# A change to a kernel

A Trainium2 kernel in raw Bass. Each change is traced through the code before it is run; then its result is given, and at the end why.

## The inputs

From the reference program:

~~~python
D_MODEL = 1024
BATCH = 1
SEQ = 512
DEPTH = 2
RET_HEADS = 4
RET_DK = 128
RET_DV = 128
RET_CHUNK = 128
ROPE_BASE = 10000.0
GDN_HEADS = 4
GDN_DK = 128
GDN_DV = 128
GDN_CHUNK = 64
SHORT_CONV = 4
RET_WIDTH = RET_HEADS * RET_DV
GDN_WIDTH = GDN_HEADS * GDN_DV
MIX0_OUT = RET_WIDTH + GDN_WIDTH
MIX0_SPLITS = (RET_HEADS * RET_DK, RET_HEADS * RET_DK, RET_WIDTH, RET_WIDTH,
               GDN_HEADS * GDN_DK, GDN_HEADS * GDN_DK, GDN_WIDTH, GDN_WIDTH,
               GDN_HEADS, GDN_HEADS)
MIX0_IN = sum(MIX0_SPLITS)
D_RNN = D_MODEL
LRU_BLOCKS = 8
LRU_BLOCK = D_RNN // LRU_BLOCKS
LRU_CONV = 4
LRU_C = 8.0
D_FF = ((8 * D_MODEL // 3 + 127) // 128) * 128
FFN_CONV = 3
EPS = 1e-6
N_EVEN = (DEPTH + 1) // 2
N_ODD = DEPTH // 2
HEAD_DIM = 64
SB_HEADS = 8
SWA_HEADS = 8
SWA_KV_HEADS = 2
WINDOW = 128
BLOCK = 128
D_FF_2 = 4 * D_MODEL
ROPE_THETA = 10000.0
NORM_EPS = 1e-6
N_BRANCHES = 2
SB_WIDTH = SB_HEADS * HEAD_DIM
SWA_Q_WIDTH = SWA_HEADS * HEAD_DIM
def setup_inputs(seed=0):
    out = dict(first_inputs(seed))
    for name, value in second_inputs(seed + 1).items():
        if name != "x":
            out[name + "_2"] = value
    return out
def setup_inputs(seed=0):
    import zlib
    import numpy as np
    out = dict(_drawn_inputs(seed))
    spreads = {}
    factors = {'gdn_out_gain': 4.845,
     'lru_b_a': 8.0,
     'lru_b_x': 8.0,
     'ffn_conv_b': 4.536,
     'mix_norm_g_2': 4.674,
     'q_norm_g_2': 8.0,
     'k_norm_g_2': 8.0,
     'sinks_2': 8.0}
    for name, (base, spread) in spreads.items():
        noise = np.random.default_rng([zlib.crc32(name.encode()), seed]).standard_normal(out[name].shape)
        drawn = base * np.exp(spread * noise) if base else spread * noise
        out[name] = __import__('jax').numpy.asarray(drawn.astype(out[name].dtype))
    for name, factor in factors.items():
        out[name] = (out[name] * factor).astype(out[name].dtype)
    return out
~~~

## The kernel

This version passes the check below. Parts that the changes do not touch are left out, as marked.

~~~python
import numpy as np
import concourse.bass as bass
import concourse.mybir as mybir
F32 = mybir.dt.float32
F32R = mybir.dt.float32r
BF16 = mybir.dt.bfloat16
ALU = mybir.AluOpType
# ... lines 8 to 13 stand in the diff
TC = T // P
HEADS = 4
DK = 128
FF_TILES = 22
LRU_TILES = 8
LAYERS2 = 2
MLP_GROUPS = 4
EPS = 1e-6
NEG = -1e30
LEVELS = 7
RAW = 4
SPLIT = 3
AHEAD = 2
# ... lines 27 to 33 left out
KEYS = 4 * T - 6 * P
LRU_ORDER = [("lru_x", m) for m in range(6)] + [("lru_ax", 0), ("lru_x", 6), ("lru_x", 7)]
LRU_ORDER += [("lru_gate", 0), ("lru_gate", 1), ("lru_ax", 1)] + [("lru_gate", m) for m in range(2, LRU_TILES)]
def vector_layout():
    cols, at = {}, 0
    for name, n in (("norm_mix", 2 * KT), ("norm_ffn", 2 * KT), ("norm_final", KT),
                    ("gdn_conv", 4 * 12), ("gdn_gain", 1), ("a_log", HEADS), ("dt_bias", HEADS),
                    ("lru_conv", 4 * 8), ("lru_conv_b", 8), ("lru_b_a", 8), ("lru_b_x", 8),
                    ("lru_lambda", 8), ("ffn_conv", 2 * 3 * 44), ("ffn_conv_b", 2 * 44),
                    ("mix_norm2", 3 * KT), ("mlp_norm2", 2 * KT), ("q_gain2", 2), ("k_gain2", 2),
                    ("sinks2", 2 * 8)):
        cols[name] = at
        at += n
# ... lines 47 to 53 stand in the diff
    CON[_n] = (NCON, _w)
    NCON += _w
NSMALL = 3 * P
PAIRS = 4
def beside_pairs(layer):
    merges = [("merge", layer, m, gate) for m in range(KEPT_GATES) for gate in range(2)]
    units = [("pair", layer, 0, 3)] + [("pair", layer, 1, n) for n in (3, 0, 1, 2)]
    units += [("pair", layer, 2, n) for n in (0, 3, 1, 2)] + merges[:1]
    return units + [("pair", layer, 3, n) for n in (0, 3, 1, 2)] + merges[1:]
def unit_order():
    units = [("ba",)] + [("mix", hd, n) for hd in range(HEADS) for n in range(8)]
    units += [("mix_out", n) for n in range(KT)]
    def ffn(layer):
# ... lines 67 to 109 left out
    def mark(self, *event):
        self.n += 1
        self.plan[event] = self.n
        return self.sem, 1
    def at(self, *event):
        return self.sem, self.plan.get(event, 1)
    def now(self):
        return self.sem, self.n
# ... lines 118 to 120 left out
    def mark(self):
        return self.sem, 1
    def at(self, u):
        return self.sem, u + 1
class Arena:
    def __init__(self, nc, name, base):
        self.nc, self.name, self.at = nc, name, base
    def take(self, name, shape, dt=F32):
        size = int(np.prod(shape[1:])) * (2 if dt == BF16 else 4)
        t = self.nc.alloc_sbuf_tensor_at(f"{name}_{self.name}", shape, dt, offset=self.at)
        self.at += -(-size // 32) * 32
        return t
class Kernel:
    def __init__(self, nc, plans, wstream, w_vec, w_con, xT, out):
        self.nc = nc
        self.wstream, self.w_vec, self.w_con, self.xT, self.out = wstream, w_vec, w_con, xT, out
        self.pe_done = Done(nc.alloc_semaphore("pe_done"), plans.setdefault("pe", {}))
        self.act_done = Done(nc.alloc_semaphore("act_done"), plans.setdefault("act", {}))
        self.dve_done = Done(nc.alloc_semaphore("dve_done"), plans.setdefault("dve", {}))
        self.pool_done = Done(nc.alloc_semaphore("pool_done"), plans.setdefault("pool", {}))
# ... lines 141 to 170 left out
        self.eps_col = sbuf("eps_col", [P, 1])
        self.rstd = sbuf("rstd", [P, T])
        self.scale = sbuf("scale", [P, T])
        self.base = arena.at
        self.lru_g = Arena(nc, "k", gates_at).take("lru_g", [P, KT, T])
        self.bank = [nc.alloc_psum_tensor(f"bank{b}", [P, T], F32) for b in range(8)]
        self.ident, self.ones, self.halves = (self.con[:, CON[n][0]:CON[n][0] + P] for n in ("ident", "ones", "halves"))
    def vcol(self, name, i=0, n=1):
        at = VEC[name] + i
        return self.vec[:, at:at + n]
    def const(self, name):
        at, w = CON[name]
        return self.w_con[:, at:at + w]
# ... lines 184 to 190 stand in the diff
    k.mpad = [take(f"pad{j}", [P, T + 3]) for j in range(3)]
    k.gate_d = take("gate_d", [P, T])
    k.land_r = [take(f"land_r{j}", [P, T]) for j in range(4)]
    k.mq, k.mk, k.mv = [[take(f"{n}{j}", [P, T]) for j in range(2)] for n in ("q", "k", "v")]
    k.vt_r = take("vt_r", [P, TC, P])
    k.pj = take("pj", [P, KEYS])
    k.mg, k.mrot, k.k_sq = [take(n, [P, T]) for n in ("g", "rot", "k_sq")]
# ... lines 198 to 204 stand in the diff
    k.mix_lands += [k.land_r[n][:] for n in (2, 0, 1, 3)]
def ffn_memory(k, arena):
    return ([arena.take(f"fpad{j}", [P, T + 2]) for j in range(2)], [arena.take(f"cv{j}", [P, T]) for j in range(2)])
def lru_memory(k):
    take = Arena(k.nc, "lru", k.base).take
    k.lpad = [take(f"pad{j}", [P, T + 3]) for j in range(2)]
    k.xr, k.rr, k.aa = take("xr", [P, LRU_TILES, T]), take("rr", [P, LRU_TILES, T]), take("aa", [P, LRU_TILES, T])
    k.aa2, k.th = take("aa2", [P, 2, T]), take("th", [P, 2, T])
    k.ii = take("ii", [P, 2, T])
    k.c8, k.half_b = take("c8", [P, 3, LRU_TILES]), take("half_b", [P, 2, LRU_TILES])
def attention_memory(k):
    arena = Arena(k.nc, "att", k.base)
    take = arena.take
# ... lines 218 to 225 left out
    arena.at = shared
# ... lines 227 to 233 left out
    k.rot = Arena(k.nc, "att", k.ssum_at).take("rot", [P, T])
# ... lines 235 to 238 left out
    arena.at = shared
    k.g_t = take("g_t", [P, 2, 2, T])
    k.m_hi, k.m_lo = take("m_hi", [P, KT, T], F32R), take("m_lo", [P, KT, T], F32R)
    arena.at = shared
# ... lines 243 to 250 left out
        self.units, self.piece, self.at = list(units), piece, 0
# ... lines 252 to 281 left out
def layer_tasks(stick, window, *fills):
    tasks = [(stick, STICK_SLOTS, 0, STICK_SLOTS / WINDOW_SLOTS), (window, WINDOW_SLOTS, 0, 1)]
    for fill, lag in fills:
        parts = len(fill.units) * PARTS
        tasks.append((filling(fill, parts), parts, lag / parts, (parts + lag) / parts))
# ... lines 287 to 291 left out
    b, at = ((2, 0), (3, 0), (5, 0), (5, 2 * P))[j]
# ... lines 293 to 297 left out
def row_tile(g):
    return TC - 1 - g % TC
def z_view(k, half, i):
    return k.bank[2 + half][:, 0:seen_keys(i)]
def wq_sums(k):
    return k.bank[7][:, 0:2 * TC].rearrange("p (n h) -> p n h", n=TC)
def part_of(y, m, part):
    return y[:, m + 4, part * 2 * P:part * 2 * P + 2 * P]
SQUARES_AT, SUMS_AT = 16, 18
def norm_slot(m, at):
    return at - 10 if m == 0 else at - PAIR_SLOTS
def ch(x, c):
# ... lines 310 to 315 stand in the diff
    pe, bank = k.nc.tensor, k.bank
    act_done, dve_done, unit_done, lo_done = k.act_done, k.dve_done, k.unit_done, k.lo_done
    mark = k.pe_done.mark
    emptied = {}
    def product(dst, slot, b, rh, rl, start, stop):
        wh = k.w_hi[:, slot, b * P:b * P + P]
        wl = k.w_lo[:, slot, b * P:b * P + P]
        pe.matmul(dst, wh, rh, start=start, stop=False)
        pe.matmul(dst, wh, rl, start=False, stop=False)
        return pe.matmul(dst, wl, rh, start=False, stop=stop)
    def blocks(u, b, ks, xh, xl, K, made=None):
        if ks[0] == 0:
# ... lines 328 to 366 left out
    def sum_squares(dst, src, stage):
        pe.wait_ge(*(k.pool_done if stage == ("ffn", 0) else dve_done).at("ssum", stage, KT - 1))
# ... lines 369 to 392 left out
    for c in range(TC):
        mm = pe.transpose(ch(bank[3], c), ch(k.mrot, c), k.ident)
# ... lines 395 to 398 left out
    g2 = k.col["g"][:].rearrange("p h c -> p (h c)")
    pe.matmul(bank[6][:, 0:HEADS * TC], k.tri_le[:], g2, start=True, stop=True)
# ... lines 401 to 410 left out
    def mixer_head(hd, fill):
# ... lines 412 to 416 left out
        for c in range(TC):
            mm = pe.matmul(ch(bank[5], c), k.col["g"][:, hd, c:c + 1].to_broadcast([P, P]), k.tri_le[:], start=True, stop=True)
        mm.then_inc(*mark("g_cols", hd))
        pe.wait_ge(*act_done.at("beta"))
        for c in range(TC):
            mm = pe.matmul(ch(bank[6], c), k.col["beta"][:, hd, c:c + 1].to_broadcast([P, P]), k.ident, start=True, stop=True)
# ... lines 423 to 428 left out
        for c in range(TC):
            pe.matmul(ch(bank[4], c), ch(mk, c), ch(mk, c), start=True, stop=True)
            mm = pe.transpose(ch(bank[3], c), ch(mk, c), k.ident)
        mm.then_inc(*mark("kk", hd))
        pe.wait_ge(*dve_done.at("fill", UNIT["mix", hd, 4]))
        if hd > 0:
            pe.wait_ge(*act_done.at("o_root", hd - 1))
        for c in range(TC):
            mm = pe.transpose(ch(bank[2], c), ch(v_r, c), k.ident)
        mm.then_inc(*mark("vr_t", hd))
        fill.part(share[1])
        pe.wait_ge(*dve_done.at("q_unit", hd))
        pe.wait_ge(*act_done.at("expg", hd))
        for c in range(TC):
            mm = pe.matmul(ch(bank[5], c), ch(mk, c), ch(mq, c), start=True, stop=True)
# ... lines 444 to 457 stand in the diff
                             3: dve_done.at("attn", hd)}[j])
                if j == 0:
                    pe.wait_ge(*act_done.at("vr_t", hd))
                pe.matmul(ret_scores(k, j), k_r[:, j * P:j * P + P], q_r[:, j * P:T],
                          start=True, stop=True).then_inc(*mark("score", hd, j))
            if following and lev == LEVELS - 1:
                norm_sums(hd + 1, "k")
            fill.part(share[3])
# ... lines 466 to 478 stand in the diff
                for c in range(TC):
                    mm = pe.transpose(ch(bank[3], c), ch(mv, c), k.ident)
# ... lines 481 to 486 stand in the diff
            mm = pe.matmul(ch(bank[5], c), ch(k.kb, c), ch(k.invT, c), start=True, stop=True)
        mm.then_inc(*mark("uw", hd))
        for c in range(TC):
            fill.part()
            pe.wait_ge(*act_done.at("wt", hd))
            pe.wait_ge(*dve_done.at("state", hd, c))
            pe.matmul(bank[6][:, 0:P], ch(mk, c), k.state[:], start=True, stop=True).then_inc(*mark("ws", hd, c))
            if c == 0 and following:
                pe.wait_ge(*act_done.at("k_root", hd + 1))
            pe.matmul(ch(bank[7], c), k.state[:], ch(mq, c), start=True, stop=False)
            if c == 0:
                if following:
# ... lines 499 to 507 left out
            pe.matmul(bank[4][:, 0:P], ch(k.kt, c), k.vnew[:], start=True, stop=True).then_inc(*mark("kv", hd, c))
            pe.matmul(ch(bank[7], c), k.vnew[:], ch(k.dec, c), start=False, stop=True).then_inc(*mark("o", hd, c))
# ... lines 510 to 533 left out
    for hd in range(HEADS):
# ... lines 535 to 573 left out
    def lru_ax(half, four):
# ... lines 575 to 577 left out
        for n in range(4 * four, 4 * four + 4):
            m = half * 4 + n // 2
            pe.wait_ge(*k.pool_done.at("lru_xr", m))
# ... lines 581 to 609 left out
    def stick(layer):
        def values(pair):
# ... lines 612 to 614 left out
            for c in range(TC):
                mm = pe.transpose(ch(bank[4], c), ch(k.lands[2], c), k.ident)
            mm.then_inc(*mark("v_t", layer, pair))
        def logits(g):
# ... lines 619 to 626 left out
            for half in range(2):
                pe.matmul(ch(z_view(k, half, i), i), k.id_b[:], k.mask_b[:, 0:P], start=False,
                          stop=True).then_inc(*mark("z", layer, g, half))
        def turned(g, half):
            pe.wait_ge(*k.pool_done.at("stick_w", layer, g, half))
            if half == 0:
                pe.wait_ge(*(act_done.at("stick_wT", layer, g - 1, 0) if g % TC else act_done.at("vt", layer, g // TC)))
            for s in range(row_tile(g) + 1):
                mm = pe.transpose(ch(turned_bank(k, half), s), ch(k.stick_w[:, half], s), k.ident)
            mm.then_inc(*mark("stick_wT", layer, g, half))
        def output(g):
# ... lines 638 to 641 left out
            for s in range(i + 1):
                for half in range(2):
                    r = slice(half * 64, half * 64 + 64)
                    mm = pe.matmul(bank[5][r, i * P:i * P + P], k.vt[:, g // TC % 2, s, r], ch(k.stick_wT[:, half], s), start=s == 0,
# ... lines 646 to 664 left out
    def window(layer):
        def sums(m):
# ... lines 667 to 669 left out
            for n in range(TC):
                mm = pe.matmul(wq_sums(k)[:, n, :], ch(k.sq, n), k.halves[:, 0:P:64], start=True, stop=True)
            mm.then_inc(*mark("wq_sum", layer, m))
        def scores(m, part):
# ... lines 674 to 681 left out
            masks = k.mask_b[:, 3 * P:5 * P].rearrange("p (o s) -> p o s", o=1).to_broadcast([P, 2, 2 * P])
# ... lines 683 to 693 left out
        def turned(m, part):
            pe.wait_ge(*dve_done.at("probs", layer, m, part))
            for half in range(2):
                for j in range(4):
                    mm = pe.transpose(ch(bank[6 + half], j), ch(k.p_t[:, half], j), k.ident)
            mm.then_inc(*mark("pT", layer, m, part))
        def output(m, part):
# ... lines 701 to 703 left out
            for at, (key, first, last, to) in enumerate(blocks):
                for half in range(2):
                    r = slice(half * 64, half * 64 + 64)
# ... lines 707 to 722 left out
    def attention(layer):
# ... lines 724 to 731 left out
        for c in range(TC):
            mm = pe.transpose(ch(bank[7], c), ch(k.wo, c), k.ident)
# ... lines 734 to 769 left out
def act_program(k):
    act, bank, vcol = k.nc.scalar, k.bank, k.vcol
    pe_done, act_done, dve_done, unit_done = k.pe_done, k.act_done, k.dve_done, k.unit_done
    hi_done, mark, now = k.hi_done, act_done.mark, act_done.now
    def w_split():
# ... lines 775 to 780 left out
        act.activation(k.w_hi[:, u % SPLIT, :], k.raw[:, u % RAW, :], ACT.Copy).then_inc(*hi_done.mark())
# ... lines 782 to 794 left out
    def summing(stage):
        return k.pool_done if stage == ("ffn", 0) else dve_done
    def next_x(stage, m, gain, both_gains=False):
        act.activation(k.x_hi[:, m, :], k.h[:, m, :], ACT.Copy, scale=gain).then_inc(*mark("x_hi", stage, m))
# ... lines 799 to 832 left out
    def taps(hd, j):
# ... lines 834 to 837 left out
        if (hd, j) != (0, CONV_ORDER[0]):
            act.wait_ge(*k.pool_done.at("conv", *((hd, 1) if j == 0 else (hd, 0) if j == 2 else (hd - 1, 2))))
        act.activation(dst[:], k.mpad[j][:, 3:], ACT.Copy, scale=vcol("gdn_conv", w0 + 3)).then_inc(*mark())
        for s in range(3):
            act.activation(k.taps[s], k.mpad[j][:, s:s + T], ACT.Copy,
# ... lines 843 to 850 left out
    act.activation(k.col["beta"][:].rearrange("p h c -> p c h"), by_tile(bank[3])[:, :, 0:HEADS],
# ... lines 852 to 863 left out
    act.activation(k.col["egl"][:], bank[7][:, 0:HEADS * TC].rearrange("p (h c) -> p h c", h=HEADS),
                   ACT.Exp).then_inc(*mark())
    act.activation(k.col["kscale"][:], k.col["gc"][:], ACT.Exp).then_inc(*mark())
    act.activation(k.col["tail"][:], k.col["tail"][:], ACT.Exp).then_inc(*mark("tail"))
    def silu(hd, which):
        j, x = {"q": (0, k.mq), "k": (1, k.mk), "v": (2, k.mv)}[which]
        x = x[hd % 2][:]
        act.wait_ge(*k.pool_done.at("conv", hd, j))
# ... lines 872 to 886 left out
    def mixer_head(hd, fill):
# ... lines 888 to 890 left out
        at = CON["ret_decay"][0] + hd * T
        act.dma_start(k.decay[:], k.w_con[:, at:at + T]).then_inc(k.decay_loaded, 16)
        act.wait_ge(*dve_done.at("dec_log", hd))
        act.activation(k.dec[:], k.dec[:], ACT.Exp).then_inc(*mark("dec", hd))
        act.activation(k.expg[:], bank[5][:], ACT.Exp).then_inc(*mark("expg", hd))
        fill.part(share[0])
        act.wait_ge(*dve_done.at("fill", UNIT["mix", hd, 7]))
        act.activation(k.mg[:], k.gate_d[:], ACT.Silu).then_inc(*mark("gate", hd))
        act.activation(k.land_r[3][:], k.land_r[3][:], ACT.Silu).then_inc(*mark("gate_r", hd))
        act.wait_ge(*pe_done.at("vr_t", hd))
        act.activation(k.vt_r[:], by_tile(bank[2]), ACT.Copy).then_inc(*mark("vr_t", hd))
        fill.part(share[1])
# ... lines 903 to 909 stand in the diff
            if following and lev in (3, 4, 5):
                silu(hd + 1, "kqv"[lev - 3])
            if lev == 5:
                ln_exp_tables()
            if following and lev == LEVELS - 1:
                norm_root(hd + 1, "k")
            fill.part(share[4])
        act.wait_ge(*pe_done.at("uw", hd))
        act.activation(k.mv[hd % 2][:], bank[4][:], ACT.Copy).then_inc(*mark("us", hd))
        act.activation(k.mk[hd % 2][:], bank[5][:], ACT.Copy).then_inc(*mark("wt", hd))
        for c in range(TC):
            fill.part()
            if c == 0:
# ... lines 923 to 926 left out
                act.activation(k.mrot[:], bank[2][:], ACT.Copy).then_inc(*mark("ret", hd))
# ... lines 928 to 936 left out
        act.activation(k.y_hi[:, hd, :], k.mrot[:], ACT.Copy).then_inc(*mark("mix_y", hd))
        act.wait_ge(*dve_done.at("o", hd))
        act.activation(k.y_hi[:, hd + HEADS, :], k.mv[hd % 2][:], ACT.Copy).then_inc(*mark("mix_y", hd + HEADS))
        fill.rest()
    for hd in range(HEADS):
# ... lines 942 to 949 left out
    def conv_ffn(layer, next_stage, next_gain, next_at):
        norm(("ffn", layer))
        pad, cv = k.ffn_mem[layer]
        for first, n in FF_GROUPS:
            for i in range(first, first + n):
# ... lines 955 to 967 left out
                act.activation(k.y_hi[:, i - first, :], cv[1][:], ACT.Copy).then_inc(*mark("ffn_y", layer, i))
# ... lines 969 to 984 left out
    def lru_x_hi(m):
        act.wait_ge(*dve_done.at("lru_conv", m))
        act.activation(k.y_hi[:, m, :], k.xr[:, m, :], ACT.Copy).then_inc(*mark("lru_xr", m))
# ... lines 988 to 1028 left out
    def lru_y(m):
        act.wait_ge(*dve_done.at("lru_out", m))
        act.activation(k.y_hi[:, m, :], k.xr[:, m, :], ACT.Copy).then_inc(*mark("lru_y", m))
# ... lines 1032 to 1083 left out
    for dst, name in ((k.masks[:, 0:P], "sb_mask"), (k.masks[:, P:4 * P], "swa_mask"), (k.cos64[:], "cos64"), (k.sin64[:], "sin64")):
# ... lines 1085 to 1092 left out
    def stick(layer):
        sigmoid_tables()
        for g in range(ROWS + 2):
            if g > 1 and (g - 1) % TC == 0:
                pair = (g - 1) // TC - 1
                act.wait_ge(*pe_done.at("att_o", layer, g - 2))
                act.activation(k.y_hi[:, pair, :], bank[5][:], ACT.Copy).then_inc(*mark("att_y", layer, pair))
            yield
            for half in range(2):
                if 1 <= g <= ROWS:
# ... lines 1103 to 1106 left out
                    act.activation(k.stick_wT[:, half, 0:seen], turned_bank(k, half)[:, 0:seen],
                                   ACT.Copy).then_inc(*mark("stick_wT", layer, g - 1, half))
                yield
            if g % TC == 0 and g < ROWS:
                pair = g // TC
                act.wait_ge(*pe_done.at("v_t", layer, pair))
                act.activation(k.vt[:, pair % 2], by_tile(bank[4]), ACT.Copy).then_inc(*mark("vt", layer, pair))
# ... lines 1114 to 1126 left out
    def window(layer):
# ... lines 1128 to 1138 left out
        def mean(m):
            act.wait_ge(*pe_done.at("wq_sum", layer, m))
            act.activation(k.rq[:, m % 2], wq_sums(k), ACT.Copy, scale=1.0 / 64).then_inc(*mark("wq_mean", layer, m))
# ... lines 1142 to 1144 left out
        for slot in window_slots():
            for m, at in slot:
# ... lines 1147 to 1150 left out
                for part in range(2):
# ... lines 1152 to 1159 left out
                    if at == PART_AT[part] + 6:
                        act.wait_ge(*pe_done.at("pT", layer, m, part))
                        for half in range(2):
                            act.activation(k.pT[:, half, :], bank[6 + half][:], ACT.Copy).then_inc(*mark("pT", layer, m, part))
                    if at == PART_AT[part] + 9:
                        act.wait_ge(*pe_done.at("wo", layer, m, part))
                        act.activation(part_of(k.y_hi, m, part), bank[6][:, 0:2 * P],
                                       ACT.Copy).then_inc(*mark("part_y", layer, m, part))
            yield
    def attention(layer):
# ... lines 1170 to 1176 left out
        act.activation(k.wvt[:], by_tile(bank[7]), ACT.Copy).then_inc(*mark("wvt", layer))
# ... lines 1178 to 1184 left out
    def merge(layer):
        for m in range(KT):
# ... lines 1187 to 1198 left out
            act.activation(k.m_hi[:, m, :], g[:, 0, :], ACT.Copy).then_inc(*mark("merged_hi", layer, m))
    for layer in range(LAYERS2):
# ... lines 1201 to 1204 left out
        for g in range(MLP_GROUPS):
            for i in range(KT):
# ... lines 1207 to 1212 left out
                act.activation(k.y_hi[:, i, :], k.rel[:, j, :], ACT.Copy).then_inc(*mark("mlp_y", layer, g, i))
# ... lines 1214 to 1222 left out
def dve_program(k):
    dve, bank, vcol = k.nc.vector, k.bank, k.vcol
    pe_done, act_done, dve_done, unit_done = k.pe_done, k.act_done, k.dve_done, k.unit_done
    mark, now = dve_done.mark, dve_done.now
    def w_low():
# ... lines 1228 to 1231 left out
        dve.tensor_tensor(k.w_lo[:, u % SPLIT, :], k.raw[:, u % RAW, :], k.w_hi[:, u % SPLIT, :].bitcast(F32),
                          ALU.subtract).then_inc(*k.lo_done.mark())
        k.next_lo += 1
    def next_x(stage, m, gain, both_gains=False):
        dve.wait_ge(*act_done.at("x_hi", stage, m))
        dve.scalar_tensor_tensor(k.x_lo[:, m, :], k.h[:, m, :], gain, k.x_hi[:, m, :].bitcast(F32), ALU.mult,
                                 ALU.subtract).then_inc(*mark("x", stage, m))
# ... lines 1239 to 1274 left out
        u, hd, n = UNIT[name], name[1], name[2]
# ... lines 1276 to 1287 left out
    scaled(k.mrot[:], bank[BANK["ba",]][:], "ba")
# ... lines 1289 to 1296 left out
    for c in range(TC):
        dve.tensor_tensor(k.t8[0][:, c, :], ch(bank[3], c)[:, HEADS:2 * HEADS], vcol("dt_bias", 0, HEADS),
# ... lines 1299 to 1302 left out
    for c in range(TC):
        dve.scalar_tensor_tensor(k.col["g"][:, :, c], k.t8[2][:, c, :], -1.0, k.neg_a[:], ALU.mult,
                                 ALU.mult).then_inc(*mark("g"))
    first.part(8)
    gl_ps = bank[7][:, 0:HEADS * TC].rearrange("p (h c) -> p h c", h=HEADS)
    gc_ps = bank[6][:, 0:HEADS * TC].rearrange("p (h c) -> p h c", h=HEADS)
    dve.wait_ge(*pe_done.at("g_sums"))
    dve.tensor_copy(k.col["gc"][:], gc_ps).then_inc(*mark())
    dve.wait_ge(*now())
    dve.tensor_tensor(k.col["tail"][:], gl_ps, k.col["gc"][:], ALU.subtract).then_inc(*mark("tail"))
    dve.wait_ge(*act_done.at("tail"))
    dve.tensor_tensor(k.col["kscale"][:], k.col["kscale"][:], k.col["beta"][:], ALU.mult).then_inc(*mark())
    first.part(8)
    dve.wait_ge(k.mix_loaded, 64)
    def scaled_tiles(dst, src, name, hd, *event):
# ... lines 1318 to 1323 stand in the diff
        dve.wait_ge(*act_done.at(which + "_root", hd))
        if which == "k":
            x = k.mk[hd % 2][:]
            dve.tensor_tensor(x, x, k.k_sq[:], ALU.mult).then_inc(*mark("k_unit", hd))
        else:
            x = k.mq[hd % 2][:]
            dve.scalar_tensor_tensor(x, x, DK ** -0.5, k.q_sq, ALU.mult, ALU.mult).then_inc(*mark("q_unit", hd))
    norm_unit(0, "k")
    norm_unit(0, "q")
    first.rest()
    def rope(x, rot, hd):
        dve.wait_ge(*now())
        dve.tensor_tensor(rot[0:64, :], x[64:128, :], k.sin128[64:128, :], ALU.mult).then_inc(*mark())
        dve.wait_ge(*now())
        dve.tensor_tensor(rot[64:128, :], x[0:64, :], k.sin128[0:64, :], ALU.mult).then_inc(*mark())
        dve.wait_ge(*now())
        dve.tensor_tensor(x[:], x[:], k.cos128[:], ALU.mult).then_inc(*mark())
        dve.wait_ge(*now())
        dve.tensor_tensor(x[:], x[:], rot[:], ALU.add).then_inc(*mark("rope", hd))
    def mixer_head(hd, fill):
# ... lines 1344 to 1350 stand in the diff
                              ALU.min).then_inc(*mark("dec_log", hd))
        fill.part(share[0])
        dve.wait_ge(*act_done.at("dec", hd))
        dve.wait_ge(*pe_done.at("beta_cols", hd))
        dve.tensor_tensor(big_u[:], k.dec[:], bank[6][:], ALU.mult).then_inc(*mark())
# ... lines 1356 to 1371 stand in the diff
            if not later:
# ... lines 1373 to 1381 stand in the diff
                scaled_tiles(k.kb, bank[3][:], "kscale", hd)
                scaled_tiles(k.kt, bank[3][:], "tail", hd, "kt", hd)
            for j in {5: (0, 1), 6: (2, 3)}.get(lev, ()):
                dve.wait_ge(*pe_done.at("score", hd, j))
                dve.wait_ge(k.decay_loaded, 16 * (hd + 1))
                if following and j == 0:
                    dve.wait_ge(*k.pool_done.at("conv", hd + 1, 2))
                dve.tensor_tensor(k.pj[:, KEY_AT[j]:KEY_AT[j] + T - j * P], ret_scores(k, j), k.decay[:, 0:T - j * P],
                                  ALU.mult).then_inc(*mark("pj", hd, j))
            if lev in (2, 3):
                rope((q_r, k_r)[lev - 2], rot, hd)
            if lev == 4:
# ... lines 1394 to 1399 left out
        for c in range(TC):
            dve.wait_ge(*act_done.at("us", hd))
            dve.wait_ge(*pe_done.at("ws", hd, c))
            dve.tensor_tensor(k.vnew[:], ch(us, c), bank[6][:, 0:P], ALU.subtract).then_inc(*mark("vnew", hd, c))
            dve.wait_ge(*pe_done.at("kv", hd, c))
            dve.scalar_tensor_tensor(k.state[:], k.state[:], k.col["egl"][:, hd, c:c + 1], bank[4][:, 0:P], ALU.mult,
# ... lines 1406 to 1410 left out
            if c == 2:
                dve.wait_ge(*act_done.at("ret_root", hd))
                dve.tensor_tensor(rot[:], rot[:], k.rstd[:], ALU.mult).then_inc(*mark("ret_scaled", hd))
            if c == 3:
                dve.wait_ge(*dve_done.at("ret_scaled", hd))
                dve.tensor_tensor(rot[:], rot[:], g_r[:], ALU.mult).then_inc(*mark("ret", hd))
# ... lines 1417 to 1424 left out
        dve.tensor_tensor(us[:], us[:], k.mg[:], ALU.mult).then_inc(*mark("o", hd))
        dve.wait_ge(*act_done.at("mix_y", hd))
        dve.tensor_tensor(k.y_lo[:, hd, :], rot[:], k.y_hi[:, hd, :].bitcast(F32),
                          ALU.subtract).then_inc(*mark("mix_y", hd))
        dve.wait_ge(*act_done.at("mix_y", hd + HEADS))
        dve.tensor_tensor(k.y_lo[:, hd + HEADS, :], us[:], k.y_hi[:, hd + HEADS, :].bitcast(F32),
                          ALU.subtract).then_inc(*mark("mix_y", hd + HEADS))
        fill.rest()
    def mix_out_piece(n, name, at):
        m, third = divmod(n * PARTS + at, 3)
        if third == 2:
            dve.wait_ge(*(unit_done.at(UNIT[name]) if at == PARTS - 1 else pe_done.at("mix_begun", m)))
# ... lines 1437 to 1442 stand in the diff
        else:
            mixer_head(hd, Fill([("mix_out", n) for n in range(6)], mix_out_piece))
    for m in range(KT):
        u = UNIT["mix_out", 6 + m // 4]
        dve.wait_ge(*(unit_done.at(u) if m % 4 == 3 else pe_done.at("mix_late", m)))
        dve.wait_ge(*dve_done.at("mix_begun", m))
        dve.tensor_tensor(k.h[:, m, :], k.h[:, m, :], bank[LATE_BANK[m]][:], ALU.add).then_inc(*mark("mix_added", m))
        if m > 0:
            next_x(("ffn", 0), m - 1, vcol("norm_ffn", m - 1))
        if m in (2, 5):
            w_low()
    next_x(("ffn", 0), KT - 1, vcol("norm_ffn", KT - 1))
    def conv_ffn(layer, next_stage, next_gain, next_at):
# ... lines 1456 to 1459 left out
        for first, n in FF_GROUPS:
            for i in range(first, first + n):
# ... lines 1462 to 1476 left out
                dve.tensor_tensor(k.y_lo[:, i - first, :], cv[1][:], k.y_hi[:, i - first, :].bitcast(F32),
                                  ALU.subtract).then_inc(*mark("ffn_y", layer, i))
# ... lines 1479 to 1506 left out
    def lru_ix(first):
        for m in range(first, first + 2):
            dve.wait_ge(*act_done.at("lru_ri", 2 * m + 1))
            dve.wait_ge(*k.pool_done.at("lru_xr", m))
# ... lines 1511 to 1527 left out
    def lru_y(m):
# ... lines 1529 to 1532 left out
        for n in range(m, m + 2):
            dve.wait_ge(*act_done.at("lru_y", n))
            dve.tensor_tensor(k.y_lo[:, n, :], k.xr[:, n, :], k.y_hi[:, n, :].bitcast(F32),
                              ALU.subtract).then_inc(*mark("lru_y", n))
# ... lines 1537 to 1585 left out
    dve.tensor_copy(k.id_b[:], k.ident).then_inc(*mark())
# ... lines 1587 to 1601 left out
        at = (layer, pair)
# ... lines 1603 to 1605 left out
    def stick(layer):
        def scan(g, half):
            seen = seen_keys(row_tile(g))
            dve.wait_ge(*act_done.at("stick_keep", layer, g, half))
            if g > 0:
                dve.wait_ge(*k.pool_done.at("stick_w", layer, g - 1, half))
            dve.tensor_tensor_scan(k.kept[:, half, T - seen:T][:, ::-1], k.keep[:, half, 0:seen][:, ::-1],
                                   k.zeros[:, 0:1].to_broadcast([P, seen]), 1.0, ALU.mult,
                                   ALU.add).then_inc(*mark("kept", layer, g, half))
        for g in range(ROWS + 2):
# ... lines 1616 to 1620 left out
            if g > 1 and (g - 1) % TC == 0:
                pair = (g - 1) // TC - 1
                dve.wait_ge(*act_done.at("att_y", layer, pair))
                dve.tensor_tensor(k.y_lo[:, pair, :], bank[5][:], k.y_hi[:, pair, :].bitcast(F32),
                                  ALU.subtract).then_inc(*mark("att_y", layer, pair))
# ... lines 1626 to 1632 left out
    def rope(dst, rot, *event):
        for a in range(0, P, 64):
            lo, hi = slice(a, a + 32), slice(a + 32, a + 64)
            for to, by in ((lo, hi), (hi, lo)):
                dve.wait_ge(*now())
                dve.tensor_tensor(rot[to, :], dst[by, :], k.sin64[by, :], ALU.mult).then_inc(*mark())
# ... lines 1639 to 1643 left out
        dve.tensor_tensor(dst[:], dst[:], rot[:], ALU.add).then_inc(*mark(*event))
        yield
    def keys(layer):
# ... lines 1647 to 1650 left out
        for _ in rope(k.wk, k.rot):
# ... lines 1652 to 1654 left out
    def window(layer):
        def queries(m):
# ... lines 1657 to 1659 left out
            yield from rope(k.wq, k.rot, "wq", layer, m)
        def sinks(m):
            at = VEC["sinks2"] + layer * 8 + m
            return k.vec[:, at:at + 5:4].rearrange("p (h o) -> p h o", o=1).to_broadcast([P, 2, 2])
# ... lines 1664 to 1682 left out
        for slot in window_slots():
            for m, at in slot:
                if at == (6 if m == 0 else 1):
                    turning = queries(m)
                for part in range(2):
# ... lines 1688 to 1697 left out
                    if at == PART_AT[part] + 10:
                        dve.wait_ge(*act_done.at("part_y", layer, m, part))
                        mm = dve.tensor_tensor(part_of(k.y_lo, m, part), bank[6][:, 0:2 * P],
                                               part_of(k.y_hi, m, part).bitcast(F32), ALU.subtract)
# ... lines 1702 to 1740 left out
    def merge(layer):
        for m in range(KT):
# ... lines 1743 to 1757 left out
            dve.tensor_tensor(k.m_lo[:, m, :], g[:, 0, :], k.m_hi[:, m, :].bitcast(F32),
                              ALU.subtract).then_inc(*mark("merged_lo", layer, m))
    for layer in range(LAYERS2):
# ... lines 1761 to 1764 left out
        for g in range(MLP_GROUPS):
            for i in range(KT):
# ... lines 1767 to 1772 left out
                dve.tensor_tensor(k.y_lo[:, i, :], k.rel[:, j, :], k.y_hi[:, i, :].bitcast(F32),
                                  ALU.subtract).then_inc(*mark("mlp_y", layer, g, i))
# ... lines 1775 to 1779 left out
def sp_program(k):
    sp = k.nc.sync
    def unit(u):
# ... lines 1783 to 1785 left out
    unit(0)
    tile_of_x(1)
    unit(1)
# ... lines 1789 to 1791 left out
    unit(2)
    sp.dma_start(k.vec[:, KT:], k.w_vec[:, KT:]).then_inc(k.vec_loaded, 16)
    unit(3)
    for dst, name in ((k.tri_le, "tri_le"), (k.cos128, "cos128"), (k.sin128, "sin128"), (k.levels, "levels")):
        sp.dma_start(dst[:], k.const(name)).then_inc(k.mix_loaded, 16)
    for u in range(RAW, N_UNITS):
        sp.wait_ge(*k.lo_done.at(u - RAW))
        unit(u)
def pool_program(k):
    pool, pe_done, dve_done, mark, now = k.nc.gpsimd, k.pe_done, k.dve_done, k.pool_done.mark, k.pool_done.now
    def conv(hd, j, sums=range(3)):
        dst = (k.mq, k.mk, k.mv)[j][hd % 2]
        pool.wait_ge(*k.act_done.at("taps", hd, j))
        for s in sums:
            pool.wait_ge(*now())
            pool.tensor_tensor(dst[:], dst[:], k.taps[s], ALU.add).then_inc(*mark("conv", hd, j))
    def mask(hd, lev):
# ... lines 1809 to 1822 stand in the diff
                conv(hd + 1, CONV_ORDER[2], range(2) if lev == 4 else range(2, 3))
    stage = ("ffn", 0)
    for m in range(1, KT):
        pool.wait_ge(*k.act_done.at("h_sq", stage, m))
        if m > 1:
            pool.wait_ge(*k.pool_done.at("ssum", stage, m - 1))
        pool.tensor_tensor(k.ssum[:], k.ssum[:], k.sq2[:, m % 2, :], ALU.add).then_inc(*mark("ssum", stage, m))
    for m in range(LRU_TILES):
        pool.wait_ge(*k.act_done.at("lru_xr", m))
        pool.tensor_tensor(k.y_lo[:, m, :], k.xr[:, m, :], k.y_hi[:, m, :].bitcast(F32),
                           ALU.subtract).then_inc(*mark("lru_xr", m))
    for layer in range(LAYERS2):
# ... lines 1835 to 1854 left out
def column_blocks(w):
    K, M = w.shape
    u = w.reshape(K // P, P, M // P, P).transpose(2, 1, 0, 3).reshape(M // P, P, K)
    return u if K == UW else np.concatenate([u, np.zeros((M // P, P, UW - K), w.dtype)], axis=2)
def unit_arrays(a):
    units = {}
    w = a["ret_gdn_w_in"][0][:, 4096:]
    units["ba",] = column_blocks(np.concatenate([w, np.zeros((D, P - w.shape[1]), w.dtype)], axis=1))[0]
    w = column_blocks(a["ret_gdn_w_in"][0][:, :4096])
    for hd in range(HEADS):
# ... lines 1865 to 1868 left out
    for n in range(KT):
        units["mix_out", n] = np.concatenate(blocks[n * KT:n * KT + KT], axis=1)
# ... lines 1871 to 1881 left out
    for half in range(2):
        units["lru_ax", half] = np.concatenate([x[0][n] for n in range(half * 4, half * 4 + 4)
# ... lines 1884 to 1887 left out
    for layer in range(LAYERS2):
        w_in = a["w_in_2"][layer]
        w = column_blocks(np.concatenate([w_in[:, :1536], w_in[:, 1536:2048][:, order], w_in[:, 2048:]], axis=1))
        both = column_blocks(np.concatenate([a["w_branch_sb_2"][layer], a["w_branch_swa_2"][layer][order]], axis=0))
# ... lines 1892 to 1908 left out
def pack_stream(a):
    units = unit_arrays(a)
    return np.stack([units[name] for name in ORDER])
def pack_vectors(a):
    def cols(x):
        x = np.asarray(x)
# ... lines 1915 to 1917 left out
    def spread(x):
        return np.broadcast_to(np.asarray(x).reshape(1, -1), (P, np.asarray(x).size))
    def twice(x):
        return np.concatenate([x.T, x.T], axis=0)
    parts = [("norm_mix", cols(a["norm_mix"])), ("norm_ffn", cols(a["norm_ffn"])),
# ... lines 1923 to 1926 left out
             ("lru_b_x", cols(a["lru_b_x"])), ("lru_lambda", cols(a["lru_lambda"])),
             ("ffn_conv", np.concatenate([taps(a["ffn_conv_w"][n]) for n in range(2)], axis=1)),
             ("ffn_conv_b", cols(a["ffn_conv_b"])), ("mix_norm2", cols(a["mix_norm_g_2"])),
             ("mlp_norm2", cols(a["mlp_norm_g_2"])), ("q_gain2", twice(a["q_norm_g_2"])),
             ("k_gain2", twice(a["k_norm_g_2"])), ("sinks2", spread(a["sinks_2"]))]
    packed = np.zeros((P, NVEC), np.float32)
    for name, x in parts:
        packed[:, VEC[name]:VEC[name] + x.shape[1]] = x
    return packed
def constants():
    r = np.arange(P)
    j, i = r[:, None], r[None, :]
# ... lines 1939 to 1947 stand in the diff
    pos = np.arange(T, dtype=np.float32)
    f = (np.float32(10000.0) ** (-np.arange(64, dtype=np.float32) / np.float32(64))).astype(np.float32)
    ang = (pos[:, None] * f[None, :]).astype(np.float32).astype(np.float64).T
    c["cos128"] = np.concatenate([np.cos(ang)] * 2, axis=0)
    c["sin128"] = np.concatenate([np.sin(ang), -np.sin(ang)], axis=0)
    f = (1.0 / (np.float32(10000.0) ** (np.arange(0, 64, 2, dtype=np.float32) / np.float32(64)))).astype(np.float32)
    ang = (pos[:, None] * f[None, :]).astype(np.float32).astype(np.float64).T
    c["cos64"] = np.concatenate([np.cos(ang)] * 4, axis=0)
    c["sin64"] = np.concatenate([np.sin(ang), -np.sin(ang)] * 2, axis=0)
    rel = np.arange(T)[None, :] - np.arange(P)[:, None]
    d = []
    for hd in range(HEADS):
        lg = np.log1p(-np.exp2(-5.0 - hd))
        d.append(np.where(rel >= 0, np.exp(lg * np.maximum(rel, 0)) * DK ** -0.5, 0.0))
    c["ret_decay"] = np.concatenate(d, axis=1)
    return np.concatenate([np.asarray(c[n], np.float32) for n, _ in CONST_W], axis=1)
def host_arrays(inputs):
    a = {k: np.asarray(v) for k, v in inputs.items()}
    return {
# ... lines 1967 to 1969 left out
        "xT": np.ascontiguousarray(a["x"][0].T.reshape(KT, P, T).transpose(1, 0, 2)),
    }
def kernel(**inputs):
# ... lines 1973 to 1976 left out
    args = [nc.dram_tensor(name, x.shape, F32, kind="ExternalInput").ap() for name, x in arrays.items()]
    args.append(nc.dram_tensor("outT", (P, KT, T), F32, kind="ExternalOutput").ap())
    build(bacc.Bacc("TRN2", target_bir_lowering=False, num_devices=1), nc, *args)
    r = run_bass_kernel_spmd(nc, [arrays], core_ids=[0])
    return np.ascontiguousarray(r.results[0]["outT"].transpose(1, 0, 2).reshape(D, T).T.reshape(1, T, D))
~~~

## The check

Each version is built for the chip and then run in the instruction-level simulator with its race detector on. The run must end, and the outputs must be finite and agree with the reference within bounds. A version can fail by a data race, a semaphore race, a deadlock, NaN or inf, wrong values, a read of memory that it has not written, or a refusal by the build. The simulator fills memory that was never written with NaN and refuses most reads of bytes that still belong to an earlier tile.

## Change 1, to the kernel above

~~~diff
--- before.py
+++ after.py
@@ -8,6 +8,7 @@
 ACT = mybir.ActivationFunctionType
 AX = mybir.AxisListType
 P = 128
+HALF = P // 2
 T = 512
 D = 1024
 KT = D // P
@@ -47,7 +48,7 @@
     return cols, at
 VEC, NVEC = vector_layout()
 CONST_W = (("ident", P), ("ones", P), ("halves", P), ("tri_le", P),
-           ("levels", LEVELS * P), ("sb_mask", P), ("swa_mask", 3 * P), ("cos128", T), ("sin128", T),
+           ("levels", LEVELS * HALF), ("sb_mask", P), ("swa_mask", 3 * P), ("cos128", T), ("sin128", T),
            ("cos64", T), ("sin64", T), ("ret_decay", HEADS * T))
 CON, NCON = {}, 0
 for _n, _w in CONST_W:
@@ -184,7 +185,7 @@
 def mixer_memory(k):
     take = Arena(k.nc, "mix", k.base).take
     k.cos128, k.sin128, k.decay = take("cos", [P, T]), take("sin", [P, T]), take("decay", [P, T])
-    k.tri_le, k.levels = take("tri_le", [P, P]), take("levels", [P, LEVELS, P])
+    k.tri_le, k.levels = take("tri_le", [P, P]), take("levels", [P, LEVELS, HALF])
     k.col = {n: take(n, [P, HEADS, TC]) for n in ("beta", "g", "gc", "egl", "tail", "kscale")}
     k.t8 = [take(f"t8{i}", [P, TC, HEADS]) for i in range(3)]
     k.neg_a = take("neg_a", [P, HEADS])
@@ -198,7 +199,8 @@
     k.q_sq = k.sq2[:, 1, :]
     k.taps = [take("tap", [P, T])[:], k.pj[:, 0:T], k.pj[:, T:2 * T]]
     k.dec, k.decb, k.expg = [take(n, [P, T]) for n in ("dec", "decb", "expg")]
-    k.um, k.xs, k.inv, k.invT = [take(n, [P, T]) for n in ("um", "xs", "inv", "invT")]
+    k.invT = take("invT", [P, T])
+    k.decd, k.um, k.xs, k.inv, k.invTd = [take(n, [P, TC * HALF]) for n in ("decd", "um", "xs", "inv", "invTd")]
     k.kb, k.kt = [take(n, [P, T]) for n in ("kb", "kt")]
     k.state, k.vnew = take("state", [P, P]), take("vnew", [P, P])
     k.mix_lands = [k.mpad[1][:, 3:], k.mpad[0][:, 3:], k.mpad[2][:, 3:], k.gate_d[:]]
@@ -310,6 +312,14 @@
     return x[:, c * P:c * P + P]
 def head_rows(half):
     return slice(half * 64, half * 64 + 64)
+def half_rows(b):
+    return slice(b * HALF, b * HALF + HALF)
+def block(x, b, c):
+    return x[half_rows(b), c * HALF:c * HALF + HALF]
+def diagonal(x, b):
+    return by_tile(x)[half_rows(b), :, half_rows(b)]
+def by_block(x):
+    return x[:, 0:TC * HALF].rearrange("p (c i) -> p c i", c=TC)
 def by_tile(x):
     return x[:].rearrange("p (c i) -> p c i", c=TC)
 def pe_program(k):
@@ -444,14 +454,21 @@
         mm.then_inc(*mark("qk", hd))
         pe.wait_ge(*dve_done.at("um", hd, 0))
         for c in range(TC):
-            mm = pe.transpose(ch(bank[6], c), ch(k.um, c), k.ident)
+            for b in range(2):
+                mm = pe.matmul(block(bank[6], b, c), block(k.um, b, c), k.ident[half_rows(b), half_rows(b)], start=True, stop=True)
         mm.then_inc(*mark("um_t", hd))
         fill.part(share[2])
         for lev in range(1, LEVELS):
-            pe.wait_ge(*k.pool_done.at("um", hd, lev))
+            if lev < LEVELS - 1:
+                pe.wait_ge(*k.pool_done.at("um", hd, lev))
             pe.wait_ge(*dve_done.at("inv", hd, lev - 1))
             for c in range(TC):
-                mm = pe.matmul(ch(bank[4], c), ch(k.um, c), ch(k.inv, c), start=True, stop=True)
+                if lev < LEVELS - 1:
+                    for b in range(2):
+                        mm = pe.matmul(block(bank[4], b, c), block(k.um, b, c), block(k.inv, b, c), start=True, stop=True)
+                else:
+                    mm = pe.matmul(block(bank[4], 1, c), k.decb[half_rows(0), c * P + HALF:c * P + P], block(k.inv, 0, c),
+                                   start=True, stop=True)
             mm.then_inc(*mark("xs", hd, lev))
             for j in {5: (0, 1), 6: (2, 3)}.get(lev, ()):
                 pe.wait_ge(*{0: dve_done.at("rope", hd), 1: dve_done.at("vb", hd), 2: dve_done.at("attn", hd),
@@ -466,13 +483,18 @@
             pe.wait_ge(*act_done.at("xs", hd, lev))
             pe.wait_ge(*dve_done.at("invT", hd, lev - 1))
             for c in range(TC):
-                mm = pe.matmul(ch(bank[6], c), ch(k.xs, c), ch(k.invT, c), start=True, stop=True)
+                if lev < LEVELS - 1:
+                    for b in range(2):
+                        mm = pe.matmul(block(bank[6], b, c), block(k.xs, b, c), block(k.invTd, b, c), start=True, stop=True)
+                else:
+                    mm = pe.matmul(block(bank[6], 0, c), block(k.xs, 1, c), block(k.invTd, 1, c), start=True, stop=True)
             mm.then_inc(*mark("invT", hd, lev))
             if lev < LEVELS - 1:
                 if lev == 1:
                     pe.wait_ge(*(dve_done.at("o", hd - 1) if hd > 0 else act_done.at("k_root", hd)))
                 for c in range(TC):
-                    mm = pe.matmul(ch(bank[7], c), ch(k.invT, c), ch(k.xs, c), start=True, stop=True)
+                    for b in range(2):
+                        mm = pe.matmul(block(bank[7], b, c), block(k.invTd, b, c), block(k.xs, b, c), start=True, stop=True)
                 mm.then_inc(*mark("inv", hd, lev))
             if lev == 2:
                 pe.wait_ge(*dve_done.at("kt", hd))
@@ -481,6 +503,7 @@
                 mm.then_inc(*mark("v_t", hd))
             fill.part(share[4])
         pe.wait_ge(*dve_done.at("invT", hd, LEVELS - 1))
+        pe.wait_ge(*k.pool_done.at("diagonal", hd))
         pe.wait_ge(*dve_done.at("pj", hd, 3))
         for c in range(TC):
             pe.matmul(ch(bank[4], c), ch(k.invT, c), ch(k.expg, c), start=True, stop=True)
@@ -903,7 +926,8 @@
         fill.part(share[2])
         for lev in range(1, LEVELS):
             act.wait_ge(*pe_done.at("xs", hd, lev))
-            act.activation(k.xs[:], bank[4][:], ACT.Copy).then_inc(*mark("xs", hd, lev))
+            r = slice(0, P) if lev < LEVELS - 1 else half_rows(1)
+            act.activation(k.xs[r, :], bank[4][r, 0:TC * HALF], ACT.Copy).then_inc(*mark("xs", hd, lev))
             fill.part(share[3])
             if following and lev < 4:
                 taps(hd + 1, CONV_ORDER[lev - 1])
@@ -1318,6 +1342,10 @@
         for c in range(TC):
             dve.tensor_scalar(ch(dst, c), src if src.shape[-1] == P else ch(src, c), k.col[name][:, hd, c:c + 1], None,
                               ALU.mult).then_inc(*mark(*event))
+    def every_block(x):
+        return x.to_broadcast([P, TC, HALF])
+    def above(x):
+        return by_tile(x)[half_rows(0), :, half_rows(1)]
     def every_tile(x):
         return x.to_broadcast([P, TC, P])
     def norm_unit(hd, which):
@@ -1344,7 +1372,8 @@
         share, following = head_shares(hd), hd + 1 < HEADS
         mk, mq, us = k.mk[hd % 2], k.mq[hd % 2], k.mv[hd % 2]
         q_r, k_r, g_r = k.land_r[0], k.land_r[1], k.land_r[3]
-        big_u, um, inv, invT, rot = k.decb, k.um, k.inv, k.invT, k.mrot
+        big_u, um, inv, invT, rot = k.decb, k.um, k.inv, k.invTd, k.mrot
+        unit = every_block(k.levels[:, LEVELS - 1:LEVELS, :])
         dve.wait_ge(*pe_done.at("g_cols", hd))
         for c in range(TC):
             dve.tensor_scalar(ch(k.dec, c), ch(bank[5], c), k.col["gc"][:, hd, c:c + 1], 0.0, ALU.subtract,
@@ -1356,16 +1385,16 @@
         dve.wait_ge(*now())
         dve.tensor_tensor(by_tile(k.dec), by_tile(k.dec), every_tile(k.tri_le[:, None, :]), ALU.mult).then_inc(*mark())
         dve.wait_ge(*pe_done.at("kk", hd))
-        dve.tensor_tensor(big_u[:], bank[4][:], big_u[:], ALU.mult).then_inc(*mark())
+        for b in range(2):
+            dve.tensor_tensor(by_block(k.decd)[half_rows(b)], diagonal(bank[4], b), diagonal(big_u, b), ALU.mult).then_inc(*mark())
         dve.wait_ge(*now())
-        dve.tensor_tensor(by_tile(um), by_tile(big_u), every_tile(k.levels[:, 0:1, :]), ALU.mult).then_inc(*mark("um", hd, 0))
+        dve.tensor_tensor(by_block(um), by_block(k.decd), every_block(k.levels[:, 0:1, :]), ALU.mult).then_inc(*mark("um", hd, 0))
         dve.wait_ge(*now())
-        dve.tensor_tensor(by_tile(invT), every_tile(k.ident[:, None, :]), by_tile(um),
-                          ALU.subtract).then_inc(*mark("invT", hd, 0))
+        dve.tensor_tensor(by_block(invT), unit, by_block(um), ALU.subtract).then_inc(*mark("invT", hd, 0))
+        dve.tensor_tensor(above(big_u), above(bank[4]), above(big_u), ALU.mult).then_inc(*mark("above", hd))
         fill.part(share[1])
         dve.wait_ge(*pe_done.at("um_t", hd))
-        dve.tensor_tensor(by_tile(inv), every_tile(k.ident[:, None, :]), by_tile(bank[6]),
-                          ALU.subtract).then_inc(*mark("inv", hd, 0))
+        dve.tensor_tensor(by_block(inv), unit, by_block(bank[6]), ALU.subtract).then_inc(*mark("inv", hd, 0))
         fill.part(share[2])
         for lev in range(1, LEVELS):
             later = following and lev == LEVELS - 1
@@ -1373,9 +1402,13 @@
                 fill.part(share[3])
             if lev < LEVELS - 1:
                 dve.wait_ge(*pe_done.at("inv", hd, lev))
-                dve.tensor_tensor(inv[:], inv[:], bank[7][:], ALU.subtract).then_inc(*mark("inv", hd, lev))
+                dve.tensor_tensor(inv[:], inv[:], bank[7][:, 0:TC * HALF], ALU.subtract).then_inc(*mark("inv", hd, lev))
             dve.wait_ge(*pe_done.at("invT", hd, lev))
-            dve.tensor_tensor(invT[:], invT[:], bank[6][:], ALU.subtract).then_inc(*mark("invT", hd, lev))
+            if lev < LEVELS - 1:
+                dve.tensor_tensor(invT[:], invT[:], bank[6][:, 0:TC * HALF], ALU.subtract).then_inc(*mark("invT", hd, lev))
+            else:
+                dve.tensor_scalar(above(k.invT), by_block(bank[6])[half_rows(0)], -1.0, None,
+                                  ALU.mult).then_inc(*mark("invT", hd, lev))
             if lev == 1:
                 dve.wait_ge(*pe_done.at("qk", hd))
                 dve.tensor_tensor(k.dec[:], bank[5][:], k.dec[:], ALU.mult).then_inc(*mark("attn", hd))
@@ -1437,6 +1470,7 @@
             dve.tensor_tensor(k.h[:, m, :], k.h[:, m, :], bank[m % 2][:], ALU.add).then_inc(*mark("mix_begun", m))
         if at == PARTS - 1:
             w_low()
+    dve.memset(by_tile(k.invT)[half_rows(1), :, half_rows(0)], 0.0).then_inc(*mark())
     for hd in range(HEADS):
         if hd + 1 < HEADS:
             mixer_head(hd, Fill([("mix", hd + 1, n) for n in range(8)], fill_piece))
@@ -1809,14 +1843,24 @@
         pool.wait_ge(*(pe_done.at("xs", hd, lev - 1) if lev > 1 else pe_done.at("um_t", hd)))
         if lev == 1:
             pool.wait_ge(*dve_done.at("invT", hd, 0))
-        pool.tensor_tensor(by_tile(k.um), by_tile(k.decb), k.levels[:, lev:lev + 1, :].to_broadcast([P, TC, P]),
+        pool.tensor_tensor(by_block(k.um), by_block(k.decd), k.levels[:, lev:lev + 1, :].to_broadcast([P, TC, HALF]),
                            ALU.mult).then_inc(*mark("um", hd, lev))
+    def diagonals(hd):
+        pool.wait_ge(*dve_done.at("invT", hd, LEVELS - 2))
+        if hd > 0:
+            pool.wait_ge(*pe_done.at("uw", hd - 1))
+        for b in range(2):
+            pool.wait_ge(*now())
+            pool.tensor_copy(diagonal(k.invT, b), by_block(k.invTd)[half_rows(b)]).then_inc(*mark("diagonal", hd))
     for j in CONV_ORDER:
         conv(0, j)
     for hd in range(HEADS):
         mask(hd, 1)
         for lev in range(2, LEVELS):
-            mask(hd, lev)
+            if lev < LEVELS - 1:
+                mask(hd, lev)
+            else:
+                diagonals(hd)
             if hd + 1 < HEADS and lev < 4:
                 conv(hd + 1, CONV_ORDER[lev - 2])
             elif hd + 1 < HEADS and lev < 6:
@@ -1939,9 +1983,11 @@
     c = {"ident": np.eye(P), "ones": np.ones((P, P)), "halves": (j // 64 == i // 64),
          "tri_le": j <= i}
     lev = []
-    for n in range(LEVELS):
+    col, row = np.arange(HALF)[None, :], r[:, None] % HALF
+    for n in range(LEVELS - 1):
         s = 1 << n
-        lev.append((j // (2 * s) == i // (2 * s)) & (j % (2 * s) < s) & (i % (2 * s) >= s))
+        lev.append((row // (2 * s) == col // (2 * s)) & (row % (2 * s) < s) & (col % (2 * s) >= s))
+    lev.append(row == col)
     c["levels"] = np.concatenate(lev, axis=1)
     c["sb_mask"] = np.where(i < j, 0.0, NEG)
     c["swa_mask"] = np.concatenate([np.full((P, P), NEG), np.where(i > j, 0.0, NEG), np.where(i <= j, 0.0, NEG)], axis=1)
~~~

### Trace

**Step 1. Hunks in order.**
- `HALF = 64`. The `levels` constant shrinks from 896 to 448 columns and `k.levels` to `[P, 7, 64]`.
- `k.invT` stays `[P, 512]`. `decd`, `um`, `xs`, `inv` and `invTd` become `[P, 256]`.
- Helpers `half_rows`, `block`, `diagonal`, `by_block`.
- PE: half-size products in banks 4, 6, 7; level 6 reads `decb` and drops the `um` wait; new wait on pool `diagonal`.
- ACT: `xs` copy of 256 columns, rows 64:128 at level 6.
- DVE: `decd`, `above`, `unit`, packed `inv`/`invTd`, level 6 writes `above(k.invT)`, one memset.
- Pool: masks on `decd`; `diagonals(hd)` replaces mask 6.
- Host: the mask table.

**Step 2. The tables.** `row = r % 64` and `col` is `[1, 64]`, so each of six masks is `[128, 64]`, and `row == col` is the seventh. The width is 7*64 = 448, matching `CONST_W` and the tile's 7*64. Levels 0 to 5 have s = 1 to 32, pairs of size 2 to 64, so none leaves a 64-block. The old level 6 (s = 64) selected exactly rows 0:64, columns 64:128. The last slice is an identity in each row half, which `unit` needs. Loading is covered by `dve.wait_ge(k.mix_loaded, 64)`, four DMAs of 16, and Pool waits on DVE `invT 0`.

**Step 3. Space.** The four old matrices took 8192 bytes; the new set takes 2048 + 5*1024 = 7168. `levels` falls by 1792 bytes. The arena shrinks.

**Step 4. First products.** For b = 0, 1, `by_block(k.decd)[half_rows(b)]` is `[64, 4, 64]`, as are `diagonal(bank[4], b)` and `diagonal(big_u, b)`. All start at partition 64b, and only one input is in PSUM. The two writes fill all 128 by 256 elements. `dve.wait_ge(*now())` follows before `um` reads them. `big_u` was completed before: the `now()` ahead of the `tri_le` multiply comes after its mark. Does the later in-place `above(big_u)` disturb the diagonal reads? It touches rows 0:64, columns 64:128 of each tile, disjoint from both diagonals.

`above` still reads bank 4. Could PE overwrite that bank at level 1? PE waits for `dve_done.at("inv", hd, 0)`, which DVE marks after `above`, so the read is finished first. The transposes between go to bank 6, after `um 0`; the `beta` columns there were consumed by the multiply that made `big_u`.

**Step 5. Transpose by matmul.** `block(k.um, b, c)` is the stationary operand, rows 64b, 64 columns; `k.ident[half_rows(b), half_rows(b)]` is a 64 by 64 identity on the same rows. The product is `um_b.T`, at output partitions 64b, columns 64c. Every byte `by_block(bank[6])` reads is written: 2 row halves by 4*64 columns. Operands start at 0 or 64, legal tile positions.

Can the two row tiles collide in one bank? The Trainium skill's PSUM page measures that fault for two row tiles in one bank and quadrant. Here b = 0 writes quadrants 0 and 1, b = 1 quadrants 2 and 3. That page also quotes the vendor's stricter wording by bank, but its measurement is by bank and quadrant. Every product has `start=True, stop=True`, so clearing written-bits harms no open sum.

**Step 6. Levels 1 to 5.** At level 1, PE computes `um.T @ inv` into bank 4, ACT copies 256 columns, PE forms `xs.T @ invTd` in bank 6 and `invTd.T @ xs` in bank 7. This is the old arithmetic restricted to blocks, exact since the masks stay inside them. DVE waits on `("inv", hd, lev)`, subtracts, then on `("invT", hd, lev)`, subtracts; the second PE read of `invTd` is marked by `inv`, waited first. Pool rewrites `um` after `pe_done.at("xs", hd, lev - 1)` from level 2 on, and at level 1 after `pe_done.at("um_t", hd)` and `dve_done.at("invT", hd, 0)`. Level 3 is the same. At level 5 the last `inv` and `invTd` are formed.

**Step 7. Level 6.** Write B for rows 0:64, columns 64:128 of U, A and E for the two diagonal blocks of I + U. PE does B.T times `block(k.inv, 0, c)`, giving B.T A^-T at output rows 64:128. ACT copies `half_rows(1)`. Then `block(k.xs, 1, c)` and `block(k.invTd, 1, c)` give A^-1 B E^-1 in bank 6 rows 0:64. DVE writes minus that into `above(k.invT)`, the right off-diagonal block of the inverse.

The removed wait was on pool `um 6`. Its data is no longer read; `decb`'s upper block was written before `inv 0`, and PE waits for `inv 5`. Row tile 0 now writes bank 4's quadrants 2 and 3, where row tile 64 wrote at level 5. Those writes finished first: PE had waited for ACT's `xs 5`, then DVE's `inv 5`. Bank 6 is likewise drained by DVE's `invT 5`, which PE waits on before its product.

**Step 8. Are all four parts of `k.invT` written before `uw`?** Upper: DVE at level 6, waited by `invT, 6`. Diagonals: two Pool copies, `[64, 4, 64]` on the same partitions, waited by `k.pool_done.at("diagonal", hd)`; `mark` stores the latest count, so the wait includes the second. Lower: the memset before the head loop, earlier on DVE than any `invT` mark. Nobody printed writes it later, so it stays zero for all heads.

**Step 9. Reuse across heads.** Pool's copies wait for `pe_done.at("uw", hd - 1)`, the last printed PE read of `invT`. DVE's upper write waits for PE `invT 6` of this head, later than that `uw`. DVE's next `invTd` write follows its `us` wait; ACT's `us` follows `uw`, and PE reached `uw` only after `diagonal`. `decd` is last read by Pool's mask 5, before PE `xs 5`, which DVE passed. `decb` is rewritten after PE `invT 6`.

**Step 10. Cycles and lost edges.** Pool at level 6 waits for DVE `invT 5`, which needs only mask 5, and for an older `uw`. No cycle follows. Convolutions finish at Pool level 5; `silu` and DVE's `pj` wait on `conv` directly, so they did not rely on mask 6. Hidden uses of the shrunken tiles are in omitted lines and cannot be checked here.

**Step 11. Forecast.** No printed fault remains. The riskiest new access is PE's read of `k.invT`, put together by DVE and Pool; `pe.wait_ge(*k.pool_done.at("diagonal", hd))` beside the DVE wait closes it, and the memset supplies the zero block. The version is expected to pass.

Verdict before the run: it passes the check (chance of passing: 88 in 100).

### Result

The version passed the check. It also gave the right result on a Trainium2 chip.

## Why change 1 passed

A near version failed with a data race:

~~~text
RaceCondition: Serialization hazard (Pool instruction with Q7 core 4 reading SBUF partitions 64-79 then Pool instruction with Q7 core 0 reading SBUF partitions 64-79): the earlier instruction is Pool instruction #28 and engine Pool is only synchronized with Pool instructions through #27 when the current instruction issues; two Q7 cores both reading, or both writing, the same 16 SBUF partitions at the same time can corrupt data and hang the Pool engine (seen on trn2 hardware). Make the Pool engine wait for the earlier instruction's completion before it issues the current one.
Earlier instruction:
[cut]
~~~

From that version to this one:

~~~diff
--- before.py
+++ after.py
@@ -1851,4 +1851,5 @@
             pool.wait_ge(*pe_done.at("uw", hd - 1))
         for b in range(2):
+            pool.wait_ge(*now())
             pool.tensor_copy(diagonal(k.invT, b), by_block(k.invTd)[half_rows(b)]).then_inc(*mark("diagonal", hd))
     for j in CONV_ORDER:
~~~

The most exposed place is `diagonals(hd)`. Its two Pool copies start at different partitions: `half_rows(0)` at 0, `half_rows(1)` at 64. Q7 cores are counted from the operand's start partition, so in the b = 1 copy core 0 handles partitions 64-79. In a full-width Pool instruction starting at 0, core 4 handles them. The message states the deciding rule: two cores must not both read, or both write, the same 16 partitions at once. The Trainium skill's GPSIMD page adds that consecutive Pool instructions are no barrier between cores.

`pool.wait_ge(*now())` inside the loop keeps it right: each copy issues only after every earlier marked Pool instruction has completed. The near version lacked only that line. Its message names core 4 then core 0, both reading 64-79, with Pool synchronized only through #27. The earlier instruction, #28, is likely the last full-width add of `conv`: it waits on `now()` itself, which would cover #27, and nothing then waited for #28. The b = 0 copy reads only rows 0:64, so it cannot be the core 4 reader.

In the other direction, the next head's `mask(hd + 1, 1)` waits for PE `um_t`, which PE marks after passing `k.pool_done.at("diagonal", hd)`.

The trace in hindsight. The forecast was right, but no step closed the risk that the near version exposed. Steps 8 to 10 came nearest: step 8 checked that PE's `diagonal` wait covers both copies, step 9 their waits on other engines, step 10 cycles. None asked what orders each copy against earlier Pool instructions, and `pool.wait_ge(*now())` is not mentioned. The byte sums recount: 4*2048 = 8192, 2048 + 5*1024 = 7168, and `levels` falls by 7*64*4 = 1792.

The simulator run settles that the shrunken tiles' uses in left-out lines, doubted in step 10, cause no failure in the check. The separate chip run gave the right result. Step 9's reuse of `invT` rests partly on "last printed" reads.

To carry over. When a change adds Pool compute instructions whose operands start at another partition than their Pool neighbours, work out which core handles each 16 partitions in both, and find a wait on the earlier instruction's completion before the later one issues.
